# A change to a kernel

A Trainium2 kernel in raw Bass. Each change is traced through the code before it is run; then its result is given, and at the end why.

## The inputs

From the reference program:

~~~python
D_MODEL = 2048
BATCH = 1
SEQ = 256
DEPTH = 1
DEC_BATCH = 8
DEC_SEQ = 8
PAST_LEN = 1024
PAGE_SIZE = 128
HEAD_DIM = 64
A_Q_HEADS = 16
A_KV_HEADS = 2
A_GROUP = A_Q_HEADS // A_KV_HEADS
A_WINDOW = 128
B_PATTERNS = ((128, 1), (512, 4), (2048, 16))
N_B_GROUPS = len(B_PATTERNS)
B_HEADS = 8
B_KEYS = 128
BLOCK = 128
D_FF = 4 * D_MODEL
ROPE_THETA = 10000.0
ALPHA = (2.0 * DEPTH) ** 0.25
BETA = (8.0 * DEPTH) ** -0.25
LN_EPS = 1e-5
NEG = -1e30
A_Q_W = A_Q_HEADS * HEAD_DIM
A_KV_W = A_KV_HEADS * HEAD_DIM
B_W = N_B_GROUPS * B_HEADS * HEAD_DIM
B_OUT_W = B_HEADS * HEAD_DIM
PROJ_W = A_Q_W + 2 * A_KV_W + 3 * B_W + 2 * D_MODEL
kernel_name = 'hybrid_swa_sink_dilated_decoder_step'
_drawn_inputs = setup_inputs
def setup_inputs(seed: int = 0) -> dict:
    key = jax.random.key(seed)
    ks = jax.random.split(key, 19)
    f32 = jnp.float32
    def nrm(k, shape, s):
        return jax.random.normal(k, shape, f32) * s
    la = min(A_WINDOW, PAST_LEN)
    lb = [min(w, PAST_LEN) for (w, _) in B_PATTERNS]
    v_scale = np.ones((PROJ_W,), np.float32)
    va0 = A_Q_W + A_KV_W
    v_scale[va0:va0 + A_KV_W] = BETA
    vb0 = A_Q_W + 2 * A_KV_W + 2 * B_W
    v_scale[vb0:vb0 + B_W] = BETA
    return {
        'x_prompt': nrm(ks[0], (BATCH, SEQ, D_MODEL), 1.0),
        'x_sample': nrm(ks[1], (DEC_BATCH, DEC_SEQ, D_MODEL), 1.0),
        'cache_a_kv': nrm(ks[2], (DEPTH, DEC_BATCH, la, 2, A_KV_HEADS, HEAD_DIM), 1.0),
        'cache_b1_kv': nrm(ks[3], (DEPTH, DEC_BATCH, lb[0], 2, B_HEADS, HEAD_DIM), 1.0),
        'cache_b2_kv': nrm(ks[4], (DEPTH, DEC_BATCH, lb[1], 2, B_HEADS, HEAD_DIM), 1.0),
        'cache_b3_kv': nrm(ks[5], (DEPTH, DEC_BATCH, lb[2], 2, B_HEADS, HEAD_DIM), 1.0),
        'w_in': nrm(ks[6], (DEPTH, D_MODEL, PROJ_W), D_MODEL ** -0.5) * jnp.asarray(v_scale),
        'a_sinks': nrm(ks[7], (DEPTH, A_KV_HEADS, A_GROUP), 0.5),
        'w_branch_a': nrm(ks[8], (DEPTH, A_Q_W, D_MODEL), BETA * A_Q_W ** -0.5),
        'w_branch_b': nrm(ks[9], (DEPTH, B_OUT_W, D_MODEL), BETA * B_OUT_W ** -0.5),
        'w_out': nrm(ks[10], (DEPTH, D_MODEL, D_MODEL), BETA * D_MODEL ** -0.5),
        'ln1_g': 1.0 + nrm(ks[11], (DEPTH, D_MODEL), 0.02),
        'ln1_b': nrm(ks[12], (DEPTH, D_MODEL), 0.02),
        'w_ff1': nrm(ks[13], (DEPTH, D_MODEL, D_FF), BETA * D_MODEL ** -0.5),
        'b_ff1': nrm(ks[14], (DEPTH, D_FF), 0.02),
        'w_ff2': nrm(ks[15], (DEPTH, D_FF, D_MODEL), BETA * D_FF ** -0.5),
        'b_ff2': nrm(ks[16], (DEPTH, D_MODEL), 0.02),
        'ln2_g': 1.0 + nrm(ks[17], (DEPTH, D_MODEL), 0.02),
        'ln2_b': nrm(ks[18], (DEPTH, D_MODEL), 0.02),
    }
def setup_inputs(seed=0):
    import zlib
    import numpy as np
    out = dict(_drawn_inputs(seed))
    spreads = {}
    factors = {'a_sinks': 200.0,
     'w_branch_b': 3.068,
     'ln1_g': 7.985,
     'ln1_b': 8.049,
     'b_ff1': 6.785,
     'b_ff2': 54.753,
     'ln2_g': 22.72,
     'ln2_b': 22.764,
     'w_branch_a': 2.791}
    for name, (base, spread) in spreads.items():
        noise = np.random.default_rng([zlib.crc32(name.encode()), seed]).standard_normal(out[name].shape)
        drawn = base * np.exp(spread * noise) if base else spread * noise
        out[name] = __import__('jax').numpy.asarray(drawn.astype(out[name].dtype))
    for name, factor in factors.items():
        out[name] = (out[name] * factor).astype(out[name].dtype)
    return out
~~~

## The kernel

This version passes the check below. Parts that the changes do not touch are left out, as marked.

~~~python
from contextlib import ExitStack
import concourse.bass as bass
import numpy as np
from concourse import mybir
F32 = mybir.dt.float32
F32R = mybir.dt.float32r
ACT = mybir.ActivationFunctionType
ALU = mybir.AluOpType
AX = mybir.AxisListType
P = 128
D = 2048
DFF = 4 * D
SEQ, DB, DT, PAST = 256, 8, 8, 1024
NTOK = SEQ + DB * DT
HD = 64
QH_A, KV_A, H_B, NG = 16, 2, 8, 3
GW = 256
KT = 4
RING = 4
NEG = -1e30
SCALE = HD ** -0.5
ALPHA = 2.0 ** 0.25
# ... lines 23 to 26 left out
KVW = 1664
CK = 9
def program(nc, a, o):
    ctx = ExitStack()
    with ctx:
        def sb(name, shape, dt=F32):
            return ctx.enter_context(nc.sbuf_tensor("s_" + name, shape, dt))
        def sem(name):
            return ctx.enter_context(nc.semaphore(name))
        raw = sb("raw", [P, RING, KT, GW])
        whi = sb("whi", [P, RING, KT, GW], F32R)
        wlo = sb("wlo", [P, RING, KT, GW], F32R)
        def overlay(*sets):
            made, base = [], []
            for k, tensors in enumerate(sets):
                with ExitStack() as own:
                    made.append([own.enter_context(nc.sbuf_tensor("s_" + n, s, d)) for n, s, d in tensors])
            size = [sum(int(np.prod(s[1:])) for _, s, _ in t) for t in sets]
            ctx.enter_context(nc.sbuf_tensor(f"hold_{len(made)}_{sets[0][0][0]}", [P, max(size)], F32))
            return made
        (xhi, xlo), (kcache, vcache, onat, kca, vca), (ohi, olo), (hhi, hlo) = overlay(
            [("xhi", [P, 16, NTOK], F32R), ("xlo", [P, 16, NTOK], F32R)],
            [("kcache", [P, 4, CK, P], F32), ("vcache", [P, CK, 512], F32),
             ("onat", [P, 512], F32), ("kca", [P, P], F32), ("vca", [P, P], F32)],
            [("ohi", [P, 12, NTOK], F32R), ("olo", [P, 12, NTOK], F32R)],
            [("hhi", [P, 16, NTOK], F32R), ("hlo", [P, 16, NTOK], F32R)],
        )
        (xraw,), (vnat, qT, kTb, kTa), (r, mhi, mlo), (_, uhi, ulo) = overlay(
            [("xraw", [P, 16, NTOK], F32)],
            [("vnat", [P, 3, KVW], F32), ("qT", [P, 20, NTOK], F32),
             ("kTb", [P, 12, NTOK], F32), ("kTa", [P, 3, NTOK], F32)],
# ... lines 58 to 69 stand in the diff
        squares = [t.rearrange("p a b n -> p (a b) n") for t in (gt[:, 0:2], gt[:, 2:4], xres[:, :, :], t2[:, :, :])]
        qTa, qTb = qT[:, 0:8], qT[:, 8:20]
        oT = sb("oT", [P, 12, NTOK])
        ident = sb("ident", [P, P])
        onesD = sb("onesD", [P, P])
        mask_p = sb("mask_p", [P, 3, 256])
# ... lines 76 to 82 stand in the diff
        ln1g, ln1b, ln2g, ln2b, bff2 = (vecs[:, 16 * k:16 * k + 16] for k in range(5))
        bff1 = vecs[:, 80:144]
        psM = [ctx.enter_context(nc.psum_tensor(f"psM{k}", [P, 2, 512], F32)) for k in range(2)]
        psT = ctx.enter_context(nc.psum_tensor("psT", [P, 2, 512], F32))
        psO = ctx.enter_context(nc.psum_tensor("psO", [P, 2, 512], F32))
        psTf = psT[:, :, :].rearrange("p a b -> p (a b)")
        gates_d = nc.dram_tensor("gates_scratch", [32, P, NTOK], F32, kind="Internal").ap()
        kvn_d = nc.dram_tensor("kv_scratch", [NTOK, 2 * KVW], F32, kind="Internal").ap()
# ... lines 91 to 98 left out
        kcopy, dup_ready = sem("kcopy"), sem("dup_ready")
        turned, turned_out = sem("turned"), sem("turned_out")
        kv_stored = [sem("kv_stored0"), sem("kv_stored1")]
        gate_stored = [sem("gate_stored0"), sem("gate_stored1")]
        out_kv, out_cache, y_out = sem("out_kv"), sem("out_cache"), sem("y_out")
        zeroed, staged = sem("zeroed"), sem("staged")
        kc_in, vc_in = sem("kc_in"), sem("vc_in")
        scores, masked, maxed, sinkmax, shifted = (sem(n) for n in ("scores", "masked", "maxed", "sinkmax", "shifted"))
        exped, denom, recip, normed = (sem(n) for n in ("exped", "denom", "recip", "normed"))
        pT, pT_out, pv, o_out = (sem(n) for n in ("pT", "pT_out", "pv", "o_out"))
# ... lines 109 to 127 left out
        def projections(eng, step):
# ... lines 129 to 140 left out
            with eng.Fori(0, 2) as i:
                for c in range(18, 20):
                    step(i * 2 + c, i, c, "v", "v")
            step(22, 0, 22, "v", "v")
            step(23, 0, 23, "gate", "v")
            step(24, 0, 24, "gate", None)
# ... lines 147 to 157 stand in the diff
                def one(d):
                    q, k = divmod(s + d, NU)
                    if isinstance(j, int):
                        number = j * NU + s + d
                        return (j + q, k, number) if 0 <= number < 4 * NU else None
                    return (j + q if q else j), k, j * NU + (s + d)
# ... lines 164 to 166 left out
            with eng.Fori(0, 3) as j:
                for s in range(PEEL, NU + PEEL):
                    body(at(j, s))
            for s in range(PEEL, NU):
                body(at(3, s))
        def wait(eng, s, value):
            if not (isinstance(value, int) and value <= 0):
                eng.wait_ge(s, value)
        block = ctx.enter_context(nc.Block())
        @block.sync
        def _(sp):
            def load(c, slot, w, row, col):
                if not (isinstance(c, int) and c < RING):
                    sp.wait_ge(lo_done, c - (RING - 1))
                src = w[bass.ds(row, KT * P), bass.ds(col, GW)].rearrange("(t p) n -> p t n", p=P)
                sp.dma_start(raw[:, slot], src).then_inc(loaded[slot], 16)
# ... lines 183 to 189 left out
            for dst, name in ((rope, "rope"), (ident, "ident"), (mask_p, "mask_p"), (mask_c, "mask_c"),
                              (mask_n, "mask_n"), (sink_p, "sink_p"), (sink_s, "sink_s"), (vecs, "vecs")):
                sp.dma_start(dst[:], a[name]).then_inc(const_in, 16)
# ... lines 193 to 214 left out
        def _(pool):
            nc.gpsimd.memset(eps[:], EPS)
            nc.gpsimd.memset(onesD[:], 1.0 / D).then_inc(zeroed, 1)
            def kcopy_step(g, i, c, kind, turn):
                if kind == "k":
                    pool.wait_ge(evac[c % 2], i + (c // 2 + 1))
                    pool.tensor_copy(kTb[:, bass.ds((g - G_K) * 2, 2)], tT[:, c % 2]).then_inc(kcopy, 1)
# ... lines 222 to 226 left out
            pool.wait_ge(kv_stored[0], 16 * 14)
            pool.wait_ge(kv_stored[1], 16 * 14)
            kv_rows = kvn_d.rearrange("t (s c) -> t s c", s=2)
            for name, col, wid, win in (("a", 0, 128, 128), ("b1", 128, 512, 128), ("b2", 640, 512, 512), ("b3", 1152, 512, 2048)):
                rows = min(win, SEQ)
                dst = o[name + "_p"][0, 0].rearrange("t s h d -> t s (h d)")
                pool.dma_start(dst, kv_rows[SEQ - rows:SEQ, :, col:col + wid]).then_inc(out_kv, 16)
                keep = min(win, PAST + DT)
                for s in range(2):
                    dst = o[name + "_s"][0, :, keep - DT:keep, s].rearrange("n t h d -> n t (h d)")
                    src = kv_rows[SEQ:NTOK, s, col:col + wid].rearrange("(n t) c -> n t c", n=DB)
                    pool.dma_start(dst, src).then_inc(out_kv, 16)
            def load_k(n):
                pool.dma_start(kcache[:].rearrange("p a c k -> p (a c k)"),
                               a["kT_b"][bass.ds(n, 1)].rearrange("n p k -> (n p) k")).then_inc(kc_in, 16)
                pool.dma_start(kca[:], a["kT_a"][bass.ds(n, 1)].rearrange("n p k -> (n p) k")).then_inc(kc_in, 16)
            def load_v(n):
                pool.dma_start(vca[:], a["cache_a_kv"][0, bass.ds(n, 1), :, 1].rearrange("n r h d -> (n r) (h d)")).then_inc(vc_in, 16)
                pool.dma_start(vcache[:].rearrange("p c k -> p (c k)"),
                               a["v_b"][bass.ds(n, 1)].rearrange("n p k -> (n p) k")).then_inc(vc_in, 16)
            pool.wait_ge(chunk_done, C_BR)
            pool.wait_ge(turned_out, 13)
            pool.wait_ge(gate_stored[0], 16 * 8)
            pool.wait_ge(gate_stored[1], 16 * 8)
            load_k(0)
# ... lines 252 to 266 stand in the diff
                    pool.dma_start(gt[:, 2 * e + k], gates_d[bass.ds(q * 2 + 16 * k, 2)].rearrange("t p n -> p t n")
                                   ).then_inc(g_in[2 * e + k], 16)
            pool.wait_ge(o_out, 4 * NU)
            pool.wait_ge(pv, 4 * NU)
            load_gates(0, 0)
            load_gates(1, 1)
            with pool.Fori(0, 3) as i:
                for e in range(2):
                    pool.wait_ge(m_sum, i * 2 + (1 + e))
                    pool.wait_ge(pv, 4 * NU)
                    load_gates(i * 2 + (2 + e), e)
            def load_x(q, e):
                pool.dma_start(xres[:, e], a["xT"][bass.ds(q * 256, 256)].rearrange("(t p) n -> p t n", p=P)
# ... lines 280 to 282 left out
            with pool.Fori(0, 3) as i:
                pool.wait_ge(evac[1], i + ((G_WO + 1) // 2))
                pool.wait_ge(pv, 4 * NU)
                load_x(i * 2 + 2, 0)
                pool.wait_ge(evac[0], i + ((G_WO + 1) // 2 + 1))
                pool.wait_ge(pv, 4 * NU)
                load_x(i * 2 + 3, 1)
            with pool.Fori(0, DB) as n:
                piece = 0
                for name, win, parts in (("a", 128, 1), ("b1", 128, 1), ("b2", 512, 2), ("b3", 2048, 4)):
                    keep, past = min(win, PAST + DT), min(win, PAST)
                    cache = a[f"cache_{name}_kv"][0]
                    rows = (keep - DT) // parts
                    for q in range(parts):
                        pool.wait_ge(lo_done, n * 30 + (C_FF + 4 * piece))
                        pool.wait_ge(pv, 4 * NU)
                        dst = o[name + "_s"][0, bass.ds(n, 1), q * rows:(q + 1) * rows].rearrange("n t s h d -> (n t) (s h d)")
                        first = past - (keep - DT) + q * rows
                        src = cache[bass.ds(n, 1), first:first + rows].rearrange("n t s h d -> (n t) (s h d)")
                        pool.dma_start(dst, src).then_inc(out_cache, 16)
# ... lines 303 to 307 left out
        def _(act):
# ... lines 309 to 317 left out
            def turn_out(g, i, c, kind):
                par = c % 2
# ... lines 320 to 324 left out
                def store(src, scol, dcol, n, done=kv_stored[par]):
                    act.dma_start(kvn_d[0:256, bass.ds(dcol, n)].rearrange("(c p) n -> p c n", p=P),
                                  src[:, 0:2, scol]).then_inc(done, 16)
                    act.dma_start(kvn_d[256:NTOK, bass.ds(dcol, n)], src[0:64, 2, scol]).then_inc(done, 16)
                if kind == "kva":
                    move(kst[:, par], slice(0, P), 0, P)
                    move(vnat, slice(0, P), P, P).then_inc(turned_out, 1)
                    act.wait_ge(turned_out, 1)
                    store(kst[:, par], slice(0, P), 0, P)
                    store(vnat, slice(0, P), KVW, P, kv_stored[1])
                elif kind == "k":
                    act.wait_ge(kv_stored[par], i * 32 + {11: 32, 12: 32, 15: 96, 16: 96}[c])
                    move(kst[:, par], slice(0, GW), 0, GW).then_inc(turned_out, 1)
                    act.wait_ge(turned_out, g - 9)
                    store(kst[:, par], slice(0, GW), (g - G_K) * GW + P, GW)
                else:
                    col = bass.ds((g - G_V) * GW + P, GW)
                    move(vnat, col, 0, GW).then_inc(turned_out, 1)
                    act.wait_ge(turned_out, g - 9)
                    store(vnat, col, (g - G_V) * GW + (KVW + P), GW)
            def step(g, i, c, kind, turn):
                par, h = c % 2, i + c // 2
# ... lines 347 to 349 left out
                ps = psM[par]
                if kind in ("q", "k", "kva"):
                    n = 1 if kind == "kva" else 2
                    if c > 0:
                        act.wait_ge(evac[1 - par], i + ((c - 1) // 2 + 1))
                    for q in range(4):
                        last = act.activation(rot[32 * q:32 * q + 32, 0:n], ps[32 * (q ^ 1):32 * (q ^ 1) + 32, 0:n, 0:NTOK],
                                              ACT.Copy)
                    if kind == "kva":
                        last = act.activation(tT[:, par, 1], ps[:, 1, 0:NTOK], ACT.Copy)
                    last.then_inc(rot_ready, 1)
                elif kind == "v":
                    act.wait_ge(turned, g - 11)
                    if c <= 18:
                        act.wait_ge(kcopy, 7 if c == 18 else 6)
                    act.activation(tT[:, par], ps[:, :, 0:NTOK], ACT.Copy).then_inc(evac[par], 1)
                else:
                    if c > 24:
                        act.wait_ge(gate_stored[par], i * 16 + 16)
                    act.activation(gstage[:, par], ps[:, :, 0:NTOK], ACT.Sigmoid).then_inc(evac[par], 1)
                    act.wait_ge(evac[par], h + 1)
                    act.dma_start(gates_d[bass.ds((g - G_G) * 2, 2)].rearrange("t p n -> p t n"), gstage[:, par]
                                  ).then_inc(gate_stored[par], 16)
                if turn:
                    turn_out(g - 1, i, c - 1, turn)
            projections(act, step)
            def exps(j, k, U):
                kind, e, qb = UNITS[k]
                par = k % 3
                s = st[:, par]
# ... lines 380 to 388 stand in the diff
                act.wait_ge(pT, U + 1)
                if kind in ("A", "B"):
                    n = (384 if kind == "B" else 256) * (qb + 1)
                    act.activation(out[:, 0:n], psTf[:, 0:n], ACT.Copy).then_inc(pT_out, 1)
                else:
                    n = 512 if kind == "SB" else P
                    act.activation(out[:, 0:n], psTf[:, 0:n], ACT.Copy)
                    act.activation(out[0:64, 512:640], psTf[0:64, 512:640], ACT.Copy).then_inc(pT_out, 1)
            def sums_evac(j, k, U):
                act.wait_ge(sums, j * 2 + (UNITS[k][1] + 1))
                act.activation(onat[:], psO[:, k % 2], ACT.Copy).then_inc(sums_out, 1)
            def o_evac(j, k, U):
                kind, e, qb = UNITS[k]
                ps = psO[:, k % 2]
                act.wait_ge(pv, U + 1)
                if kind in ("A", "B"):
                    part = slice(64 * e, 64 * e + 64) if kind == "B" else slice(0, P)
                    tile = j + (8 if kind == "B" else 4 * e)
                    last = act.activation(oT[part, bass.ds(tile, 1), P * qb:P * qb + P],
                                          ps[part, 0:P].rearrange("p (a n) -> p a n", a=1), ACT.Copy)
                elif kind == "SB":
                    for hh in range(2):
                        src = ps[64 * hh:64 * hh + 64, 0:64].rearrange("p (a c h e) -> p a h e c", a=4, c=4, h=2)[:, :, hh]
                        dst = oT[64 * hh:64 * hh + 64, 8:12, bass.ds(j * 16 + (SEQ + 8 * e), 8)].rearrange("p a (e c) -> p a e c", e=2)
                        last = act.activation(dst, src, ACT.Copy)
                else:
                    for kv in range(2):
                        for w in range(2):
                            src = ps[64 * kv:64 * kv + 64, 64 * kv:64 * kv + 64].rearrange("p (t w i) -> p t w i", t=4, w=2)[:, :, w]
                            dst = oT[64 * w:64 * w + 64, 4 * kv:4 * kv + 4, bass.ds(j * 16 + (SEQ + 8 * e), 8)]
                            last = act.activation(dst, src, ACT.Copy)
                last.then_inc(o_out, 1)
            exps(0, 0, 0)
            def attend(at):
                if at(1):
                    exps(*at(1))
                turned_probs(*at(0))
                if at(-2) and UNITS[at(-2)[1]][0] == "SB":
                    o_evac(*at(-2))
# ... lines 428 to 433 stand in the diff
                act.activation(ohi[:, 4 * j:4 * j + 4], oT[:, 4 * j:4 * j + 4], ACT.Copy).then_inc(o_hi, 1)
            with act.Fori(0, 2) as i:
                for q in range(4):
                    for j in range(3):
                        s = 3 * q + j
                        split(i * 3 + (C_BR // 4 + 1 + s // 4), s % 4)
                    act.wait_ge(m_sum, i * 4 + (q + 1))
                    act.activation(mhi[:, bass.ds(i * 8 + 2 * q, 2)], t2[:, q % 2], ACT.Copy).then_inc(m_hi, 1)
# ... lines 442 to 444 left out
            def layer_norm(li, gam, bet):
# ... lines 446 to 450 left out
                act.activation(lnrow[:, 2], psT[:, 1, 0:NTOK], ACT.Sqrt, bias=eps[:, 0:1]).then_inc(rooted, 1)
                for p in range(4):
                    act.wait_ge(scaled, 4 * li + p + 1)
                    for t in range(4 * p + 2, 4 * p + 4):
                        last = act.activation(r[:, t], r[:, t], ACT.Identity, bias=bet[:, t:t + 1], scale=gam[:, t:t + 1])
                    last.then_inc(affine_a, 1)
# ... lines 457 to 464 left out
            def up(b, q, c):
                par = 1 - c
# ... lines 467 to 469 left out
                for t in range(2):
                    last = act.activation(t2[:, c, t], psM[par][:, t, 0:NTOK], ACT.Relu,
                                          bias=bff1[:, bass.ds(b * 16 + q * 4 + (2 * c + t), 1)])
                last.then_inc(evac[par], 1)
                act.wait_ge(u_done, b * 8 + q * 2 + (c + 1))
                act.activation(uhi[:, bass.ds(q * 4 + 2 * c, 2)], t2[:, c], ACT.Copy).then_inc(u_hi, 1)
# ... lines 476 to 490 left out
        def _(dve):
# ... lines 492 to 494 left out
                    dve.wait_ge(chunk_done, q * 4 + (slot - RING + 1))
                dve.tensor_tensor(wlo[:, slot], raw[:, slot], whi[:, slot].bitcast(F32), ALU.subtract).then_inc(lo_done, 1)
            for j in range(4):
                dve.wait_ge(x_hi, j + 1)
                dve.tensor_tensor(xlo[:, 4 * j:4 * j + 4], xraw[:, 4 * j:4 * j + 4],
# ... lines 500 to 509 stand in the diff
                dst = {"q": lambda: qT[:, bass.ds(g * 2, 2)],
                       "k": lambda: tT[:, par], "kva": lambda: tT[:, par, 0:1]}[kind]()
                cos, sin = (rope[:, k:k + 1].broadcast_to([P, n, NTOK]) for k in range(2))
                dve.wait_ge(chunk_done, g * 4 + 4)
                if kind == "k" and c > 11:
                    dve.wait_ge(turned, g - 11)
                    dve.wait_ge(kcopy, g - 11)
                dve.wait_ge(rot_ready, g + 1)
                dve.tensor_tensor(dst, psM[par][:, 0:n, 0:NTOK], cos, ALU.mult).then_inc(rope_a, 1)
                dve.tensor_tensor(rot[:, 0:n], rot[:, 0:n], sin, ALU.mult).then_inc(rope_b, 1)
                dve.wait_ge(rope_a, g + 1)
                dve.wait_ge(rope_b, g + 1)
                dve.tensor_tensor(dst, dst, rot[:, 0:n], ALU.add).then_inc(evac[par], 1)
                if kind == "kva":
                    dve.wait_ge(evac[par], h + 1)
                    src = tT[:, par, 0]
                    dve.tensor_copy(kTa[:, 0], src)
                    for kv in range(2):
                        for half in range(2):
# ... lines 529 to 572 stand in the diff
                ps = psM[par][:, :, :].rearrange("p a (b n) -> p (a b) n", b=2)
                s, Sp = st[:, k % 3], S[:, k % 3]
                nk = P * (qb + 1)
                pm = mask_p[:, :, 256 - nk:256]
                dve.wait_ge(scores, U + 1)
                wait(dve, pT, U - 2)
                if kind == "B":
                    nh, n = 1, 3 * nk
                    last = dve.scalar_tensor_tensor(Sp[:, 0:n].rearrange("p (g k) -> p g k", g=3), ps[:, 0:3, 0:nk], SCALE, pm,
                                                    ALU.mult, ALU.add)
                elif kind == "A":
                    nh, n = 2, nk
                    for hh in range(2):
                        last = dve.scalar_tensor_tensor(Sp[:, hh * nk:hh * nk + nk], ps[:, 2 * hh, 0:nk], SCALE, pm[:, 0], ALU.mult, ALU.add)
                else:
                    b0, nb = (0, 3) if kind == "SB" else (3, 1)
                    nh, n = 1, 192 * nb
                    cached, new = (Sp[:, P * nb * h:(P + 64 * h) * nb].rearrange("p (g k) -> p g k", g=nb) for h in range(2))
                    dve.scalar_tensor_tensor(cached, ps[:, 0:nb, 0:P], SCALE, mask_c[:, b0:b0 + nb], ALU.mult, ALU.add)
                    win = bass.ds(j * (-16) + (56 - 8 * e), 64)
                    last = dve.scalar_tensor_tensor(new, ps[:, 0:nb, P:192], SCALE, mask_n[:, b0:b0 + nb, win],
                                                    ALU.mult, ALU.add)
# ... lines 595 to 607 stand in the diff
                kind, e, qb = UNITS[k]
# ... lines 609 to 624 stand in the diff
                if at(1):
                    front(*at(1))
                back(*at(0))
            units(dve, attend)
            for j in range(3):
                dve.wait_ge(o_hi, j + 1)
                dve.tensor_tensor(olo[:, 4 * j:4 * j + 4], oT[:, 4 * j:4 * j + 4], ohi[:, 4 * j:4 * j + 4].bitcast(F32),
                                  ALU.subtract).then_inc(o_lo, 1)
            with dve.Fori(0, 2) as i:
                for q in range(4):
# ... lines 635 to 640 left out
                    dve.tensor_tensor(t1[:], psM[1][:, :, 0:NTOK], gt[:, 2 * (q % 2)], ALU.mult).then_inc(evac[1], 1)
# ... lines 642 to 645 left out
                    dve.tensor_tensor(t2[:, q % 2], psM[0][:, :, 0:NTOK], gt[:, 2 * (q % 2) + 1], ALU.mult).then_inc(evac[0], 1)
                    dve.wait_ge(evac[1], i * 4 + (q + G_BR // 2 + 1))
                    dve.wait_ge(evac[0], i * 4 + (q + (G_BR + 1) // 2 + 1))
                    dve.tensor_tensor(t2[:, q % 2], t1[:], t2[:, q % 2], ALU.add).then_inc(m_sum, 1)
                    dve.wait_ge(m_hi, i * 4 + (q + 1))
                    dve.tensor_tensor(mlo[:, bass.ds(i * 8 + 2 * q, 2)], t2[:, q % 2], mhi[:, bass.ds(i * 8 + 2 * q, 2)].bitcast(F32),
                                      ALU.subtract).then_inc(m_lo, 1)
            def add_sum(pair, group, n):
                dve.wait_ge(*group)
                dve.wait_ge(summed, n - 1)
                dve.tensor_tensor(lnrow[:, 0:2], lnrow[:, 0:2], pair, ALU.add).then_inc(summed, 1)
            dve.memset(lnrow[:, 0:2], 0.0).then_inc(summed, 1)
            with dve.Fori(0, 4) as i:
                for c in range(2):
# ... lines 660 to 664 left out
                    dve.scalar_tensor_tensor(pair, xres[:, c], ALPHA, psM[1 - c][:, :, 0:NTOK],
                                             ALU.mult, ALU.add).then_inc(evac[1 - c], 1)
                    add_sum(pair, (evac[1 - c], i + ((G_WO + c) // 2 + 1)), i * 2 + (c + 2))
            def layer_norm(li, gam, bet):
                part = [r[:, 4 * p:4 * p + 4] for p in range(4)]
                def pair_up(p):
                    dve.wait_ge(squared, 4 * li + p + 1)
                    dve.tensor_tensor(squares[p][:, 0:2], squares[p][:, 0:2], squares[p][:, 2:4], ALU.add).then_inc(paired, 1)
# ... lines 673 to 677 left out
                for p in range(4):
                    dve.tensor_tensor(part[p], part[p], psT[:, 0:1, 0:NTOK].broadcast_to([P, 4, NTOK]), ALU.subtract).then_inc(centred, 1)
# ... lines 680 to 684 left out
                dve.reciprocal(lnrow[:, 0], lnrow[:, 2]).then_inc(rstd, 1)
                dve.wait_ge(rstd, li + 1)
                for p in range(4):
                    dve.tensor_tensor(part[p], part[p], lnrow[:, 0:1].broadcast_to([P, 4, NTOK]), ALU.mult).then_inc(scaled, 1)
                    dve.wait_ge(scaled, 4 * li + p + 1)
                    for t in range(4 * p, 4 * p + 2):
                        last = dve.tensor_scalar(r[:, t], r[:, t], gam[:, t:t + 1], bet[:, t:t + 1], ALU.mult, ALU.add)
                    last.then_inc(affine_d, 1)
# ... lines 693 to 698 left out
            for t in range(16):
                last = dve.tensor_scalar(r[:, t], r[:, t], ALPHA, bff2[:, t:t + 1], ALU.mult, ALU.add)
            last.then_inc(r_init, 1)
            dve.wait_ge(r_init, 1)
            def up(b, q, c):
# ... lines 704 to 706 left out
                dve.tensor_tensor(t2[:, c], t2[:, c], t2[:, c], ALU.mult).then_inc(u_done, 1)
                dve.wait_ge(u_hi, b * 8 + q * 2 + (c + 1))
                part = bass.ds(q * 4 + 2 * c, 2)
                dve.tensor_tensor(ulo[:, part], t2[:, c], uhi[:, part].bitcast(F32), ALU.subtract).then_inc(u_lo, 1)
            def down(b, q, c, last=False):
# ... lines 712 to 716 left out
                dve.tensor_tensor(part, part, psM[1 - c][:, :, 0:NTOK], ALU.add).then_inc(evac[1 - c], 1)
# ... lines 718 to 726 left out
            dve.memset(lnrow[:, 0:2], 0.0).then_inc(summed, 1)
# ... lines 728 to 737 left out
        def _(pe):
# ... lines 739 to 753 left out
            def turn(g, i, c):
                par = c % 2
                pe.wait_ge(evac[par], i + (c // 2 + 1))
                if c > 10:
                    pe.wait_ge(turned_out, g - 10)
# ... lines 759 to 763 left out
            def step(g, i, c, kind, turned_kind):
                par, h = c % 2, i + c // 2
                if c >= 2:
                    pe.wait_ge(evac[par], h)
# ... lines 768 to 776 left out
            def unit_scores(j, k, U):
                kind, e, qb = UNITS[k]
                ps = psM[k % 2][:, :, :].rearrange("p a (b n) -> p (a b) n", b=2)
                if k in STAGED:
                    pe.wait_ge(staged, j * NSTAGE + STAGED[k])
                wait(pe, masked, U - 1)
# ... lines 783 to 806 left out
                mm.then_inc(scores, 1)
            def turn_probs(j, k, U):
                kind, e, qb = UNITS[k]
                Sp = S[:, k % 3]
                pe.wait_ge(normed, U + 1)
                wait(pe, pT_out, U)
# ... lines 813 to 815 left out
                else:
                    full = 4 if kind == "SB" else 1
# ... lines 818 to 821 left out
            def unit_values(j, k, U):
                kind, e, qb = UNITS[k]
# ... lines 824 to 826 left out
                pe.wait_ge(pT_out, U + 1)
                wait(pe, o_out, U - 1)
                if kind == "B":
                    for t in range(nb):
                        g, kb = divmod(t, qb + 1)
                        mm = pe.matmul(out[64 * e:64 * e + 64, 0:P], VB[:, kb, g, 64 * e:64 * e + 64], PTk[:, t * P:t * P + P],
                                       start=t == 0, stop=t == nb - 1)
                elif kind == "A":
                    for hh in range(2):
                        for kb in range(qb + 1):
                            t = hh * (qb + 1) + kb
                            mm = pe.matmul(out[64 * hh:64 * hh + 64, 0:P], vnat[:, kb, 64 * e:64 * e + 64], PTk[:, t * P:t * P + P],
                                           start=kb == 0, stop=kb == qb)
                elif kind == "SB":
# ... lines 841 to 845 left out
                    pe.matmul(out, PTk[:, 384:512], vnat[:, 2, P:P + 512], start=False, stop=False, skip_group_check=True)
                    pe.matmul(out, PTk[0:64, 512:640], vnat[0:64, 2, P + 1024:P + 1536], start=False, stop=True,
                              skip_group_check=True).then_inc(sums, 1)
                    return
                else:
                    pe.matmul(out[:, 0:P], vca[:], PTk[:, 0:P], start=True, stop=False)
                    mm = pe.matmul(out[:, 0:P], vnat[0:64, 2, 0:P], PTk[0:64, 512:640], start=False, stop=True)
                mm.then_inc(pv, 1)
            def turn_sums(j, k, U):
                pe.wait_ge(sums_out, j * 2 + (UNITS[k][1] + 1))
                rows = ident[:, :].rearrange("p (c w) -> p c w", c=4)
                for pr in range(4):
                    mm = pe.matmul(psO[:, k % 2, 16 * pr:16 * pr + 16].rearrange("p (c w) -> p c w", c=4),
                                   onat[:, P * pr:P * pr + P], rows[:, :, 4 * pr:4 * pr + 4], start=True, stop=True)
                mm.then_inc(pv, 1)
# ... lines 861 to 864 left out
            def attend(at):
                if at(2):
                    unit_scores(*at(2))
                turn_probs(*at(0))
                if at(-2) and UNITS[at(-2)[1]][0] == "SB":
                    turn_sums(*at(-2))
# ... lines 871 to 876 stand in the diff
                    s = 3 * q
                    pe.wait_ge(evac[1], i * 4 + (q + G_BR // 2))
                    for j in range(2):
                        pe.wait_ge(o_lo, j + 1)
                        chunk(i * 12 + (C_BR + s + j), (s + j) % 4, psM[1], ohi, olo, 4 * j, j == 0, j == 1)
                    pe.wait_ge(evac[0], i * 4 + (q + G_BR // 2 + 1))
# ... lines 883 to 888 left out
            def layer_norm(li):
                pe.wait_ge(summed, 9 * li + 9)
                for t in range(2):
                    mm = pe.matmul(psT[:, 0, 0:NTOK], onesD[:], lnrow[:, t], start=t == 0, stop=t == 1)
                mm.then_inc(mean_ready, 1)
                for p in range(4):
                    pe.wait_ge(paired, 4 * li + p + 1)
                    for t in range(2):
                        mm = pe.matmul(psT[:, 1, 0:NTOK], onesD[:], squares[p][:, t], start=p == t == 0, stop=p + t == 4)
# ... lines 898 to 919 left out
def constants():
# ... lines 921 to 924 left out
    cos, sin = np.cos(ang.astype(np.float64)), np.sin(ang.astype(np.float64))
    rope = np.stack([np.tile(cos, (4, 1)), np.tile(np.concatenate([-sin, sin]), (2, 1))], 1).astype(np.float32)
    mask_p = np.full((P, NG, 256), NEG, np.float32)
    q, s = np.arange(P)[:, None], np.arange(256)[None, :]
    for g, dil in enumerate(DIL):
        dist = P + q - s
        mask_p[:, g] = np.where((dist >= 0) & (dist % dil == 0) & (dist < 128 * dil), 0, NEG)
    mask_c = np.full((P, 4, P), NEG, np.float32)
    mask_n = np.full((P, 4, 120), NEG, np.float32)
    key = np.arange(P)
    for row in range(P):
        c, w = divmod(row, 32)
        if w < 16:
            i = c + 4 * (w % 2)
            mask_c[row, 0] = np.where(P + i - key < 128, 0, NEG)
            mask_c[row, 1] = np.where(512 + i - (4 * key + c) < 512, 0, NEG)
            mask_c[row, 2] = np.where(4 * (key % 2) + c == i, 0, NEG)
            for g, dil in enumerate(DIL):
                for t in range(DT):
# ... lines 944 to 946 left out
        mask_c[row, 3] = np.where(P + i - key < 128, 0, NEG)
        mask_n[row, 3, 56:57 + i] = 0
    return {"rope": rope, "ident": np.eye(P, dtype=np.float32), "mask_p": mask_p, "mask_c": mask_c, "mask_n": mask_n}
def layouts(inputs):
    c = np.ascontiguousarray
    tiles = lambda v: v.reshape(-1, P).T
    x = np.concatenate([inputs["x_prompt"].reshape(SEQ, D), inputs["x_sample"].reshape(DB * DT, D)])
    ka, k1, k2, k3 = (inputs[n][0, :, :, 0] for n in _CACHES)
    va, v1, v2, v3 = (inputs[n][0, :, :, 1] for n in _CACHES)
    def chunks(t1, t2, t3):
        t3 = t3.reshape(DB, 64, 4, 4, H_B, HD)[:, :, 0:2].reshape(DB, P, 4, H_B, HD)
# ... lines 958 to 964 stand in the diff
        "sink_p": c(np.broadcast_to(sinks, (P, QH_A))), "sink_s": c(sink_s),
        "vecs": c(np.concatenate([tiles(inputs[n][0]) for n in ("ln1_g", "ln1_b", "ln2_g", "ln2_b", "b_ff2", "b_ff1")], 1)),
    }
    out.update({n: c(inputs[n]) for n in _CACHES + _WEIGHTS})
    return out
def kernel(**inputs):
    import concourse.bacc as _bacc
    from concourse.bass_utils import run_bass_kernel_spmd as _run
    inputs = {n: np.asarray(v) for n, v in inputs.items()}
# ... lines 974 to 983 left out
    y = np.ascontiguousarray(g["yT"].T)
    return (y[:SEQ].reshape(1, SEQ, D), y[SEQ:].reshape(DB, DT, D), g["a_p"], g["a_s"], g["b1_p"], g["b1_s"],
            g["b2_p"], g["b2_s"], g["b3_p"], g["b3_s"])
~~~

## The check

Each version is built for the chip and then run in the instruction-level simulator with its race detector on. The run must end, and the outputs must be finite and agree with the reference within bounds. A version can fail by a data race, a semaphore race, a deadlock, NaN or inf, wrong values, a read of memory that it has not written, or a refusal by the build. The simulator fills memory that was never written with NaN and refuses most reads of bytes that still belong to an earlier tile. The race detector takes semaphore waits and drains, with what follows from them, as order. Queue order serves between TensorE's matmuls and transposes, except in the row-tile case below; on another engine it does not order a compute instruction's write after an earlier compute instruction's read, whatever the distance. It also counts as data races, when nothing orders them, two engines on one PSUM bank and 32-partition quadrant, reads included; two matmuls from different row tiles of one tiling mode into one bank and quadrant; and two Pool instructions in which different Q7 cores both read or both write the same 16 partitions, the cores being counted from each operand's start partition. A wait on an engine's compute instruction covers its earlier compute instructions. Most reads of SBUF or PSUM bytes last written under another tensor's name are refused, padding included.

## Change 1, to the kernel above

~~~diff
--- before.py
+++ after.py
@@ -58,12 +58,12 @@
             [("r", [P, 16, NTOK], F32), ("mhi", [P, 16, NTOK], F32R), ("mlo", [P, 16, NTOK], F32R)],
             [("r_again", [P, 16, NTOK], F32), ("uhi", [P, 16, NTOK], F32R), ("ulo", [P, 16, NTOK], F32R)],
         )
-        (tT, rot, kst, gstage, rope), (QB, KB, VB, QA, QbS, QaS, S, PT), (gt, xres, t1, t2, lnrow) = overlay(
+        (tT, rot, kst, rope, gstage), (QB, KB, VB, QA, S, PT, QbS, QaS), (gt, xres, t1, t2, lnrow) = overlay(
             [("tT", [P, 2, 2, NTOK], F32), ("rot", [P, 2, NTOK], F32), ("kst", [P, 2, 3, GW], F32),
-             ("gstage", [P, 2, 2, NTOK], F32), ("rope", [P, 2, NTOK], F32)],
+             ("rope", [P, 2, NTOK], F32), ("gstage", [P, 2, 2, NTOK], F32)],
             [("QB", [P, 3, 256], F32), ("KB", [P, 3, 256], F32), ("VB", [P, 2, 3, P], F32),
-             ("QA", [P, 2, 256], F32), ("QbS", [P, 3, 4, P], F32), ("QaS", [P, P], F32),
-             ("S", [P, 3, 768], F32), ("PT", [P, 2, 768], F32)],
+             ("QA", [P, 2, 256], F32), ("S", [P, 3, 768], F32), ("PT", [P, 2, 768], F32),
+             ("QbS", [P, 3, 4, P], F32), ("QaS", [P, P], F32)],
             [("gt", [P, 4, 2, NTOK], F32), ("xres", [P, 2, 2, NTOK], F32), ("t1", [P, 2, NTOK], F32),
              ("t2", [P, 2, 2, NTOK], F32), ("lnrow", [P, 3, NTOK], F32)],
         )
@@ -76,7 +76,7 @@
         mask_c = sb("mask_c", [P, 4, P])
         mask_n = sb("mask_n", [P, 4, 120])
         sink_p = sb("sink_p", [P, QH_A])
-        sink_s = sb("sink_s", [P, 2])
+        sink_s = sb("sink_s", [P, 1])
         vecs = sb("vecs", [P, 5 * 16 + 64])
         eps = sb("eps", [P, 2])
         st = sb("st", [P, 3, 16])
@@ -147,11 +147,13 @@
             with eng.Fori(0, 7) as i:
                 for c in range(25, 27):
                     step(i * 2 + c, i, c, "gate", None)
-        UNITS = [("B", 0, 0), ("B", 0, 1), ("SB", 0, 0), ("SA", 0, 0), ("A", 0, 0), ("A", 0, 1),
-                 ("B", 1, 0), ("B", 1, 1), ("SB", 1, 0), ("SA", 1, 0), ("A", 1, 0), ("A", 1, 1)]
+        UNITS = [("B", 0, 0), ("B", 0, 1), ("A", 0, 0), ("A", 0, 1), ("SB", 0, 0), ("SA", 0, 0),
+                 ("B", 1, 0), ("B", 1, 1), ("A", 1, 0), ("A", 1, 1), ("SB", 1, 0), ("SA", 1, 0)]
         NU = len(UNITS)
-        STAGED = {0: 1, 2: 2, 3: 3, 4: 4, 8: 5, 9: 6}
+        STAGED = {0: 1, 2: 2, 4: 3, 5: 4, 10: 5, 11: 6}
         NSTAGE = len(STAGED)
+        SINKED = {2: 1, 3: 2, 5: 3, 8: 4, 9: 5, 11: 6}
+        NSINK = len(SINKED)
         PEEL = 2
         def units(eng, body):
             def at(j, s):
@@ -252,15 +254,15 @@
             load_v(0)
             with pool.Fori(0, 3) as i:
                 for e in range(2):
-                    pool.wait_ge(scores, i * NU + (4 + 6 * e))
+                    pool.wait_ge(scores, i * NU + (6 + 6 * e))
                     pool.wait_ge(chunk_done, C_BR)
                     load_k(i * 2 + (1 + e))
-                    pool.wait_ge(pv, i * NU + (5 + 6 * e))
+                    pool.wait_ge(pv, i * NU + (6 + 6 * e))
                     pool.wait_ge(chunk_done, C_BR)
                     load_v(i * 2 + (1 + e))
-            pool.wait_ge(scores, 3 * NU + 4)
+            pool.wait_ge(scores, 3 * NU + 6)
             load_k(7)
-            pool.wait_ge(pv, 3 * NU + 5)
+            pool.wait_ge(pv, 3 * NU + 6)
             load_v(7)
             def load_gates(q, e):
                 for k in range(2):
@@ -380,9 +382,11 @@
                 act.wait_ge(shifted, U + 1)
                 nh, n = {"A": (2, P * (qb + 1)), "B": (1, 384 * (qb + 1)), "SB": (1, 576), "SA": (1, 192)}[kind]
                 for hh in range(nh):
-                    act.activation(S[:, par, hh * n:hh * n + n], S[:, par, hh * n:hh * n + n], ACT.Exp,
-                                   bias=s[:, 2 + hh:3 + hh], accum_out=s[:, 4 + hh:5 + hh])
-                act.activation(s[:, 6:6 + nh], s[:, 12:12 + nh], ACT.Exp).then_inc(exped, 1)
+                    last = act.activation(S[:, par, hh * n:hh * n + n], S[:, par, hh * n:hh * n + n], ACT.Exp,
+                                          bias=s[:, 2 + hh:3 + hh], accum_out=s[:, 4 + hh:5 + hh])
+                if k in SINKED:
+                    last = act.activation(s[:, 6:6 + nh], s[:, 12:12 + nh], ACT.Exp)
+                last.then_inc(exped, 1)
             def turned_probs(j, k, U):
                 kind, e, qb = UNITS[k]
                 out = PT[:, k % 2]
@@ -428,6 +432,7 @@
                 if at(-1):
                     (sums_evac if UNITS[at(-1)[1]][0] == "SB" else o_evac)(*at(-1))
             units(act, attend)
+            o_evac(3, NU - 2, 4 * NU - 2)
             o_evac(3, NU - 1, 4 * NU - 1)
             act.wait_ge(o_out, 4 * NU)
             for j in range(3):
@@ -500,10 +505,51 @@
                                   xhi[:, 4 * j:4 * j + 4].bitcast(F32), ALU.subtract).then_inc(x_lo, 1)
                 split(0, j, first=True)
             dve.wait_ge(const_in, 16 * 8)
+            def stage(j, k, U):
+                kind, e, qb = UNITS[k]
+                if k == 0:
+                    wait(dve, pv, U - 4)
+                    q4, k4 = (t.rearrange("p (g a) n -> p g a n", g=3) for t in (qTb, kTb[:, :, :]))
+                    dve.tensor_copy(QB[:], q4[:, :, bass.ds(j, 1), 0:256].rearrange("p g a n -> p g (a n)"))
+                    dve.tensor_copy(KB[:], k4[:, :, bass.ds(j, 1), 0:256].rearrange("p g a n -> p g (a n)"))
+                    for kb in range(2):
+                        last = dve.tensor_copy(VB[:, kb], vnat[:, kb, P:KVW].rearrange("p (g n) -> p g n", g=3)[:, :, bass.ds(j * P, P)])
+                elif k == 2:
+                    q2 = qTa.rearrange("p (a b) n -> p a b n", a=2)
+                    last = dve.tensor_copy(QA[:], q2[:, :, bass.ds(j, 1), 0:256].rearrange("p a b n -> p a (b n)"))
+                elif kind == "SB":
+                    for g in range(3):
+                        for hh in range(2):
+                            src = qTb[64 * hh:64 * hh + 64, 4 * g:4 * g + 4, bass.ds(j * 16 + (SEQ + 8 * e), 8)].rearrange("p a (e c) -> p a c e", e=2)
+                            for pr in range(4):
+                                dst = QbS[64 * hh:64 * hh + 64, g, pr].rearrange("p (c w) -> p c w", c=4)[:, :, 4 * pr + 2 * hh:4 * pr + 2 * hh + 2]
+                                last = dve.tensor_copy(dst, src[:, pr])
+                elif kind == "SA":
+                    for kv in range(2):
+                        for w in range(2):
+                            dst = QaS[64 * kv:64 * kv + 64, 64 * kv:64 * kv + 64].rearrange("p (t w i) -> p t w i", t=4, w=2)[:, :, w]
+                            src = qTa[64 * w:64 * w + 64, 4 * kv:4 * kv + 4, bass.ds(j * 16 + (SEQ + 8 * e), 8)]
+                            last = dve.tensor_copy(dst, src)
+                else:
+                    return
+                last.then_inc(staged, 1)
+            def stage_first():
+                dve.wait_ge(turned_out, 13)
+                dve.wait_ge(kcopy, 7)
+                dve.wait_ge(kv_stored[0], 16 * 14)
+                dve.wait_ge(kv_stored[1], 16 * 14)
+                dve.memset(QbS[:], 0.0)
+                dve.tensor_copy(vnat[64:P, 2, P:P + 512], vnat[0:64, 2, P + 512:P + 1024])
+                dve.memset(QaS[:], 0.0).then_inc(zeroed, 1)
+                dve.wait_ge(zeroed, 2)
+                for k in range(3):
+                    stage(0, k, k)
             def step(g, i, c, kind, turn):
                 par, h = c % 2, i + c // 2
                 for j in range(4):
                     split(g + 1, j)
+                if c == 24:
+                    stage_first()
                 if kind in ("v", "gate"):
                     return
                 n = 1 if kind == "kva" else 2
@@ -529,44 +575,6 @@
                             last = dve.tensor_copy(kTa[64 * half:64 * half + 64, 1 + kv], src[64 * kv:64 * kv + 64])
                     last.then_inc(kcopy, 1)
             projections(dve, step)
-            dve.wait_ge(turned_out, 13)
-            dve.wait_ge(kcopy, 7)
-            dve.wait_ge(kv_stored[0], 16 * 14)
-            dve.wait_ge(kv_stored[1], 16 * 14)
-            dve.wait_ge(gate_stored[0], 16 * 8)
-            dve.wait_ge(gate_stored[1], 16 * 8)
-            dve.memset(QbS[:], 0.0)
-            dve.tensor_copy(vnat[64:P, 2, P:P + 512], vnat[0:64, 2, P + 512:P + 1024])
-            dve.memset(QaS[:], 0.0).then_inc(zeroed, 1)
-            dve.wait_ge(zeroed, 2)
-            def stage(j, k, U):
-                kind, e, qb = UNITS[k]
-                if k == 0:
-                    wait(dve, pv, U - 4)
-                    q4, k4 = (t.rearrange("p (g a) n -> p g a n", g=3) for t in (qTb, kTb[:, :, :]))
-                    dve.tensor_copy(QB[:], q4[:, :, bass.ds(j, 1), 0:256].rearrange("p g a n -> p g (a n)"))
-                    dve.tensor_copy(KB[:], k4[:, :, bass.ds(j, 1), 0:256].rearrange("p g a n -> p g (a n)"))
-                    for kb in range(2):
-                        last = dve.tensor_copy(VB[:, kb], vnat[:, kb, P:KVW].rearrange("p (g n) -> p g n", g=3)[:, :, bass.ds(j * P, P)])
-                elif k == 4:
-                    q2 = qTa.rearrange("p (a b) n -> p a b n", a=2)
-                    last = dve.tensor_copy(QA[:], q2[:, :, bass.ds(j, 1), 0:256].rearrange("p a b n -> p a (b n)"))
-                elif kind == "SB":
-                    for g in range(3):
-                        for hh in range(2):
-                            src = qTb[64 * hh:64 * hh + 64, 4 * g:4 * g + 4, bass.ds(j * 16 + (SEQ + 8 * e), 8)].rearrange("p a (e c) -> p a c e", e=2)
-                            for pr in range(4):
-                                dst = QbS[64 * hh:64 * hh + 64, g, pr].rearrange("p (c w) -> p c w", c=4)[:, :, 4 * pr + 2 * hh:4 * pr + 2 * hh + 2]
-                                last = dve.tensor_copy(dst, src[:, pr])
-                elif kind == "SA":
-                    for kv in range(2):
-                        for w in range(2):
-                            dst = QaS[64 * kv:64 * kv + 64, 64 * kv:64 * kv + 64].rearrange("p (t w i) -> p t w i", t=4, w=2)[:, :, w]
-                            src = qTa[64 * w:64 * w + 64, 4 * kv:4 * kv + 4, bass.ds(j * 16 + (SEQ + 8 * e), 8)]
-                            last = dve.tensor_copy(dst, src)
-                else:
-                    return
-                last.then_inc(staged, 1)
             def front(j, k, U):
                 kind, e, qb = UNITS[k]
                 par = k % 2
@@ -595,13 +603,13 @@
                 last.then_inc(masked, 1)
                 dve.wait_ge(masked, U + 1)
                 dve.tensor_reduce(s[:, 0:nh], Sp[:, 0:nh * n].rearrange("p (h k) -> p h k", h=nh), AX.X, ALU.max).then_inc(maxed, 1)
-                if kind == "A":
-                    sink = sink_p[:, bass.ds(j * 2 + 8 * e, 2)]
-                else:
-                    sink = sink_s[:, 0:1] if kind == "SA" else sink_s[:, 1:2]
                 dve.wait_ge(maxed, U + 1)
+                if k not in SINKED:
+                    dve.tensor_scalar(s[:, 2:3], s[:, 0:1], -1.0, None, ALU.mult).then_inc(shifted, 1)
+                    return
+                sink = sink_p[:, bass.ds(j * 2 + 8 * e, 2)] if kind == "A" else sink_s[:]
                 dve.tensor_tensor(s[:, 0:nh], s[:, 0:nh], sink, ALU.max).then_inc(sinkmax, 1)
-                dve.wait_ge(sinkmax, U + 1)
+                dve.wait_ge(sinkmax, j * NSINK + SINKED[k])
                 dve.tensor_scalar(s[:, 2:2 + nh], s[:, 0:nh], -1.0, None, ALU.mult)
                 dve.tensor_tensor(s[:, 12:12 + nh], sink, s[:, 0:nh], ALU.subtract).then_inc(shifted, 1)
             def back(j, k, U):
@@ -609,16 +617,19 @@
                 s, Sp = st[:, k % 3], S[:, k % 3]
                 nh, n = {"A": (2, P * (qb + 1)), "B": (1, 384 * (qb + 1)), "SB": (1, 576), "SA": (1, 192)}[kind]
                 dve.wait_ge(exped, U + 1)
-                dve.tensor_tensor(s[:, 8:8 + nh], s[:, 4:4 + nh], s[:, 6:6 + nh], ALU.add).then_inc(denom, 1)
-                dve.wait_ge(denom, U + 1)
-                dve.reciprocal(s[:, 10:10 + nh], s[:, 8:8 + nh]).then_inc(recip, 1)
+                total = s[:, 4:4 + nh]
+                if k in SINKED:
+                    total = s[:, 8:8 + nh]
+                    dve.tensor_tensor(total, s[:, 4:4 + nh], s[:, 6:6 + nh], ALU.add).then_inc(denom, 1)
+                    dve.wait_ge(denom, j * NSINK + SINKED[k])
+                dve.reciprocal(s[:, 10:10 + nh], total).then_inc(recip, 1)
                 dve.wait_ge(recip, U + 1)
                 for hh in range(nh):
                     last = dve.tensor_scalar(Sp[:, hh * n:hh * n + n], Sp[:, hh * n:hh * n + n], s[:, 10 + hh:11 + hh], None, ALU.mult)
                 last.then_inc(normed, 1)
-            for k in range(3):
-                stage(0, k, k)
             front(0, 0, 0)
+            dve.wait_ge(gate_stored[0], 16 * 8)
+            dve.wait_ge(gate_stored[1], 16 * 8)
             def attend(at):
                 if at(3):
                     stage(*at(3))
@@ -871,6 +882,7 @@
                 if at(-1):
                     unit_values(*at(-1))
             units(pe, attend)
+            turn_sums(3, NU - 2, 4 * NU - 2)
             unit_values(3, NU - 1, 4 * NU - 1)
             with pe.Fori(0, 2) as i:
                 for q in range(4):
@@ -958,7 +970,7 @@
         return np.concatenate([t1[:, :, None], t2.reshape(DB, P, 4, H_B, HD), t3], 2)
     kT_b = chunks(k1, k2, k3).reshape(DB, P, CK, 4, P).transpose(0, 4, 3, 2, 1)
     sinks = inputs["a_sinks"].reshape(QH_A)
-    sink_s = np.stack([np.repeat(sinks, DT), np.full(P, NEG, np.float32)], 1)
+    sink_s = np.repeat(sinks, DT)[:, None]
     out = {
         "xT": c(x.T), "kT_b": c(kT_b).reshape(DB, P, 4 * CK * P), "v_b": chunks(v1, v2, v3).reshape(DB, P, CK * 512),
         "kT_a": c(ka.reshape(DB, P, P).transpose(0, 2, 1)),
~~~

### Trace

1. The hunks in order.
 - Overlay: `gstage` moves to the end of the projection set; `QbS`, `QaS` move to the end of the attention set.
 - `sink_s` becomes `[P, 1]`.
 - `UNITS`: A units now precede SB/SA; `STAGED` is renumbered; `SINKED`, `NSINK` are new.
 - Pool: `scores`/`pv` thresholds for `load_k`/`load_v`.
 - ACT `exps`: the sink exp runs only for sinked units. ACT tail: an extra `o_evac(3, NU - 2, ...)`.
 - DVE: `stage` moves up, new `stage_first` runs at `c == 24`, the `gate_stored` waits move after `front(0, 0, 0)`, and `front`/`back` skip sink work when `k not in SINKED`.
 - PE tail: an extra `turn_sums`. Host: `sink_s` is one column.

2. Overlay offsets in floats per partition, NTOK = 320.
 - Projection set: tT 0-1280, rot 1280-1920, kst 1920-3456, rope 3456-4096, gstage 4096-5376.
 - Attention set: QB 0-768, KB 768-1536, VB 1536-2304, QA 2304-2816, S 2816-5120, PT 5120-6656, QbS 6656-8192, QaS 8192-8320.
 - Set totals are unchanged (5376 and 8320), so space does not grow.

3. Does early staging write bytes still in use? `stage_first` runs at g = 24 while gates still use gstage (4096-5376). Its writes are QB, KB, VB, QA (0-2816), QbS, QaS (6656 and up) and `vnat`. None touches gstage. They do touch tT, rot and part of kst.
 - tT is read by PE transposes, by Pool and by DVE. `turned_out` 13 is one kva, six k and six v moves, and ACT makes each after the PE turn. `kcopy` 7 covers Pool.
 - rot's last reader is the rope add that increments `evac`; PE `turn` waits on that, so `turned_out` 13 covers DVE's own earlier read as well.
 - kst is read by store DMAs, and both `kv_stored` waits ask for the full 16 * 14.
 - Each gets its wait before the first write.

4. Is anything new read unready? `qT` came from DVE; its `evac` is followed through PE and `turned_out`. `kTb` comes from Pool, under `kcopy`. `vnat` is complete at 13. The copy into `vnat[64:P, 2, ...]` reads rows 0:64, already moved. `zeroed` reaches 2 through Pool's one and DVE's one, before any stage copy.

5. Can the step-24 block hang? `split(25, 3)` needs `chunk_done` 100, so PE finishes group 24; PE there needs `evac[0]` from group 22. The turn of 22 lies in PE's step 23, and ACT's `turn_out(22)` in ACT's step 23, which does not depend on DVE's later work. Stores drain by themselves. DVE resumes with `split(26, ...)`. No cycle appears.

6. The removed wait: `gate_stored` now follows `front(0, 0, 0)`. That front writes within S[:, 0] = 2816-3584, which lies over kst and rope only. kst is drained; rope reads were closed by `dve.wait_ge(rope_a, g + 1)` and `rope_b`. S[:, 1] is 3584-4352 and reaches gstage, but `front(1)` stands in `attend`, after the waits. PT is written by ACT after `pT`, thus after `normed`, which is later still. Closed.

7. A second duty of that removed wait: formerly `staged` could not reach 1 before all gate stores, hence not before ACT finished reading psM for groups 37 and 38. Now PE's `unit_scores(0)`, writing psM[0], can find `staged` at 1 much earlier. PE therefore needs its own wait on `evac[0]` 20 and `evac[1]` 19. The printed `unit_scores` has none; the entry to PE's attention, lines 861 to 864, is left out, as are 783 to 806. This stays undecided on the printed text.

8. Unit numbering: k = 0,1 B; 2,3 A; 4 SB; 5 SA; 6,7 B; 8,9 A; 10 SB; 11 SA. Staging happens at k = 0, 2, 4, 5, 10, 11, matching `STAGED` 1 to 6. `stage_first` calls k = 0, 1, 2; k = 1 returns; `attend` at U = 0 starts with unit 3, which returns, and U = 1 stages unit 4.

9. Overwrites by later stages.
 - QB/KB/VB for j+1 are staged in body 9: `wait(dve, pv, U - 4)` is 12j + 8, units 0 to 7, the last B included. SB's `pv` comes in `turn_sums`, ahead of the next `unit_values`, so the count stays in unit order.
 - QA for j+1 is staged in body 11, after `front(11)` waited for 12j + 12 scores; the last A is unit 9.
 - QbS for unit 10 is staged in body 7, after scores of 7; the previous SB is 4. QaS for 11 in body 8, likewise after 5.

10. Cache reload: `scores` 6 covers units 4 and 5; `pv` 6 covers SB and SA values. The second load waits 12. The tail waits 42 for batch 7. Unit 10 needs batch 1, requested at scores 6, so no cycle.

11. Tail: PEEL bodies end at U = 47. There PE runs values of 46 (SB), and ACT runs `sums_evac(46)`. PE then runs `turn_sums(46)`, waiting `sums_out` 3*2+2 = 8, and values of 47, waiting `o_out` 46. ACT runs `o_evac(46)` then `o_evac(47)`. `o_out` reaches 48. The extra calls fit exactly.

12. psO: SB still has even k. Values of unit 6 reuse psO[:, 0] and wait `o_out` 5, which includes unit 4. PT: ACT's body 6 rewrites PT[:, 0] after `sums_evac(4)` waited on `sums`, so SB's reads of PT are finished.

13. Sink counts: A at 2, 3, 8, 9 and SA at 5, 11 give six per j; `sinkmax` and `denom` are incremented only there, with waits j * 6 + 1..6. j = 3, k = 11 waits 24 of 24.

14. Unsinked path: `s[:, 2:3]` is computed after `maxed`; ACT's last exp carries `exped`; DVE takes the reciprocal of `s[:, 4:5]` after `exped`, on bytes ACT wrote. Slot reuse three units later is separated by `recip`, `shifted` and `exped` waits. Dropping a NEG sink changes no live row. Unused SB rows hold only -1e30, so exp gives 1 and the sum is 576: finite, and `turn_sums` picks only w below 16.

15. `sink_s`: 16 heads repeated 8 times gives `[128, 1]`, row 64kv + 16t + 8w + i for head 8kv + 2t + w, correct. `sink_s[:]` matches nh = 1. The DRAM declaration is unprinted, though the array is the natural source of its shape.

16. Later overlays: `lnrow` 5760-6720 lies on PT and the start of QbS; it is written after the branch phase, whose inputs depend on all `pv` and `o_out`.

17. No fault follows from printed lines. The riskiest new access is early QB/KB/VB/QA staging over tT, rot and kst, closed by `dve.wait_ge(turned_out, 13)`, `kcopy` 7 and the two `kv_stored` waits. The residual danger is the PE entry to psM in step 7. The forecast is a pass.

Verdict before the run: it passes the check (chance of passing: 77 in 100).

### Result

The version passed the check.

## Why change 1 passed

A near version deadlocked:

~~~text
DeadlockException: Deadlock detected!
simulate(): machine quiescent with 15 timeline(s) still parked — deadlock:
  The program has branches, so an instruction said to be still to come may never run.
  Core 0: ACT is stuck at I-1863 (Activation, kernel.py:423): pv (Sem145) is 47 and must be >= 48. Everything found on this core that adds to it has run; PE I-7414 (Matmult, kernel.py:862)
~~~

From that version to this one:

~~~diff
--- before.py
+++ after.py
@@ -433,4 +433,5 @@
                     (sums_evac if UNITS[at(-1)[1]][0] == "SB" else o_evac)(*at(-1))
             units(act, attend)
+            o_evac(3, NU - 2, 4 * NU - 2)
             o_evac(3, NU - 1, 4 * NU - 1)
             act.wait_ge(o_out, 4 * NU)
@@ -882,4 +883,5 @@
                     unit_values(*at(-1))
             units(pe, attend)
+            turn_sums(3, NU - 2, 4 * NU - 2)
             unit_values(3, NU - 1, 4 * NU - 1)
             with pe.Fori(0, 2) as i:
~~~

One place where this change can break is the end of the attention pipeline. The reordered `UNITS` makes the SB unit `k` = 10 the last but one, unit 46 of 0 to 47.

An SB unit finishes late. In `attend`, PE runs `turn_sums` and ACT runs `o_evac` for an SB unit only when it stands at `at(-2)`, two bodies later; ACT's `o_evac` for the other kinds runs at `at(-1)`. For unit 46 that would be body 48, but the bodies end at 47. With SB at `k` = 8 earlier, the loop still reached it.

The near version's message shows the gap. Each unit adds one to `pv`, and SB adds its one in `turn_sums`, not in `unit_values`. Without `turn_sums(3, NU - 2, 4 * NU - 2)` the count ends at 47. ACT is stuck at "must be >= 48", which matches `act.wait_ge(pv, U + 1)` in `o_evac(3, NU - 1, 4 * NU - 1)`, where U is 47; that this is the stuck instruction is likely. All adders found had run.

The two added lines drain it: `turn_sums` waits `sums_out` 8, which `sums_evac(46)` supplies in body 47, and `o_evac(3, NU - 2, 4 * NU - 2)` moves the result out. With `turn_sums` alone, `o_out` would stop at 47 below `act.wait_ge(o_out, 4 * NU)` (not run). The rule comes from the code and the message: a wait needs as many increments as it asks.

The trace in hindsight. The forecast was right. Step 11 decided it: the recount gives `sums_out` 3*2+2 = 8, `o_out` 46 before the values of 47, then `pv` and `o_out` 48. 

Step 17 named the early staging as the riskiest access; the near version's run shows that the tail drain was a place where a version of this change did break.

Step 7 rested on left-out lines: whether PE waits for `evac` 20 and 19 before writing psM. The passing run settles that the race detector found nothing there; it does not print the line. Step 15's DRAM shape was also unprinted, and the build accepted it. Neither settles anything about the chip.

To carry over. When units of a software pipeline are reordered, check for each unit with an extra late stage that the loop still reaches that stage, and count each semaphore's increments to the last wait after the loop.
